# A change to a kernel

A Trainium2 kernel in raw Bass. Each change is traced through the code before it is run; then its result is given, and at the end why.

## The inputs

From the reference program:

~~~python
D_MODEL = 1024
BATCH = 1
SEQ = 512
DEPTH = 1
EPS = 1e-6
N_MOD = 6
CONV_WIDTH = D_MODEL
CONV_KERNEL = 31
MLSTM_HEADS = 4
MLSTM_HEAD_DIM = D_MODEL // MLSTM_HEADS
MLSTM_WIDTH = MLSTM_HEADS * MLSTM_HEAD_DIM
QK_CONV = 4
CHUNK = 64
D_FF = ((8 * D_MODEL + 3 * 256 - 1) // (3 * 256)) * 256
N_GLU = 2 * CONV_WIDTH
N_QK = 2 * MLSTM_WIDTH
N_V = MLSTM_WIDTH
N_O = MLSTM_WIDTH
N_IF = 2 * MLSTM_HEADS
N_MERGE = 2 * D_MODEL
N_IN = N_GLU + N_QK + N_V + N_O + N_IF + N_MERGE
IN_SPLITS = (N_GLU, N_GLU + N_QK, N_GLU + N_QK + N_V, N_GLU + N_QK + N_V + N_O,
             N_GLU + N_QK + N_V + N_O + N_IF)
F_BIAS_OFFSET = N_GLU + N_QK + N_V + N_O + MLSTM_HEADS
DEPTH_2 = 2
N_MIXERS = 3
BLOCK = 128
ROPE_THETA = 500000.0
ROPE_FRAC = 4
NEG_INF = -1e30
A_HEADS = 8
A_QK_DIM = 128
A_ROPE_DIM = A_QK_DIM // ROPE_FRAC
A_NOPE_DIM = A_QK_DIM - A_ROPE_DIM
A_V_DIM = 128
A_KV_RANK = 256
IDX_HEADS = 16
IDX_DIM = 64
TOPK_MAX = 256
B_HEADS = 16
B_KV_HEADS = 4
B_WINDOW = 128
def setup_inputs(seed=0):
    out = dict(first_inputs(seed))
    for name, value in second_inputs(seed + 1).items():
        if name != "x":
            out[name + "_2"] = value
    return out
def setup_inputs(seed=0):
    import zlib
    import numpy as np
    out = dict(_drawn_inputs(seed))
    spreads = {}
    factors = {'conv_dw_b': 5.385,
     'conv_ln_b': 8.0,
     'b_conv_pw': 5.262,
     'qk_conv_b': 8.0,
     'mlstm_norm_g': 3.018,
     'g_mem_2': 8.0,
     'g_final_2': 8.7,
     'a_kv_norm_2': 8.0,
     'b_sinks_2': 30.759,
     'f_conv_b_2': 17.639,
     'g_ffn_2': 8.0}
    for name, (base, spread) in spreads.items():
        noise = np.random.default_rng([zlib.crc32(name.encode()), seed]).standard_normal(out[name].shape)
        drawn = base * np.exp(spread * noise) if base else spread * noise
        out[name] = __import__('jax').numpy.asarray(drawn.astype(out[name].dtype))
    for name, factor in factors.items():
        out[name] = (out[name] * factor).astype(out[name].dtype)
    return out
~~~

## The kernel

This version passes the check below. Parts that the changes do not touch are left out, as marked.

~~~python
from contextlib import ExitStack
import concourse.bass as bass
import concourse.mybir as mybir
import numpy as np
F32 = mybir.dt.float32
F32R = mybir.dt.float32r
I32 = mybir.dt.int32
ACT = mybir.ActivationFunctionType
ALU = mybir.AluOpType
AX = mybir.AxisListType.X
P = 128
T = 512
TB = T // P
D = 1024
DT = D // P
HEADS = 4
KW = 31
QW = 4
# ... lines 19 to 23 left out
IDX_HEADS = 16
# ... lines 25 to 28 left out
OUTSIDE = -3.0e38
CHOSEN = -3.2e38
SLOT = DT * 2 * P
OUT_K = 10
LAST_POOL = 2
# ... lines 34 to 40 stand in the diff
    ("glu", 8), ("qk", 8), ("gates", 1), ("v", 4), ("o", 4),
    ("merge_mlstm", 4), ("merge_conv", 4), ("conv_pw", 4), ("mix_out", 4),
    ("a_mem", 2), *ffn_stages(0), ("a_keys", 1), ("a_idx", 4), ("a_kv", 1), ("a_qmem", 1), ("a_q", 4), ("a_uk", 1), ("a_uv", 1),
    ("a_out", 8), *ffn_stages(1),
    ("b_mem", 2), ("b_q", 4), ("b_k", 1), ("b_v", 1), ("b_qmem", 1), ("b_out", 8), *ffn_stages(2),
# ... lines 46 to 49 left out
def job_table():
    first, loaded, split, before, n, count = {}, {}, [], [], 0, [0, 0]
    for name, jobs in STAGES:
        first[name] = n
        for j in range(jobs):
            count[n % 2] += 16 * PIECES.get(name, 1)
            loaded[n] = count[n % 2]
            before.append(sum(split[n % 2::2]))
# ... lines 58 to 72 left out
def seven_at(k, part, i):
    return k in SEVEN and (0 if part else 2) <= i < PARTS[part][1] // 2
def upper_counts():
    n, at = 1, {}
    def did(*event):
        nonlocal n
# ... lines 79 to 86 stand in the diff
                for e in range(6):
                    did(k, part, 0, e)
            for i in range(tiles // 2):
                if i == 0 and seven_at(k, part, 0):
                    did(k, part, 0, "first")
# ... lines 92 to 94 left out
                if i == part == 0 and k in SEVEN:
                    did(k, "token_sum", 2)
                    did(k, "token_sum", 0)
                if i + 1 < tiles // 2:
                    did(k, part, i + 1, "half")
                if seven_at(k, part, i + 1):
                    did(k, part, i + 1, "first")
                if i == part == 0 and k in SEVEN:
# ... lines 103 to 105 left out
def sum_counts():
    n, at = 4, {}
    for k in SEVEN:
        at[k] = n
        n += 4
        for part, (_, tiles) in enumerate(PARTS):
# ... lines 112 to 114 left out
                    n += 4
                if seven_at(k, part, i) and k == 0:
                    n += 1
                    at[k, part, i, "late"] = n
    return at
# ... lines 120 to 127 stand in the diff
           ("g_last", 8), ("kv_g", 2), ("fconv_w", 2 * FT * 3), ("fconv_b", 2 * FT), ("sinks", B_HEADS),
           ("b_if", 1)]
COL, NCOL = {}, 0
for _name, _n in COLUMNS:
    COL[_name] = NCOL
# ... lines 133 to 142 left out
def constants():
# ... lines 144 to 146 left out
    for name, half, heads in (("rot32", 16, 1), ("rot64", 8, 2)):
        m = np.zeros((P, P))
        for h in range(heads):
            for j in range(half):
                m[64 * h + half + j, 64 * h + j] = -1.0
                m[64 * h + j, 64 * h + half + j] = 1.0
# ... lines 153 to 208 left out
def build(nc, io):
    ctx = ExitStack()
    with ctx:
        def sb(name, shape, dt=F32):
            return ctx.enter_context(nc.sbuf_tensor(name, shape, dt))
        def sem(name):
            return ctx.enter_context(nc.semaphore(name))
        x_at = -(-nc.sbuf_base // 32) * 32
        xT = sb("xT", [P, DT, T])
# ... lines 218 to 261 left out
        rows = region(4, T)
        cum_f, g_row, neg_m, em_row = (rows[0:HEADS, i, :] for i in range(4))
        n_squared = rows[:, 0, 0:P]
        pos_int, ang = probs_t[:, 0, :].bitcast(I32), probs_t[:, 1, :]
        v_tok = xT[:].rearrange("p a b -> p (a b)").rearrange("p (b n) -> p b n", n=D)
# ... lines 267 to 284 left out
        h_split = [split_at("h_hi", [P, DT, T], hT_at), split_region("h_lo", DT, T)]
# ... lines 286 to 288 left out
        mixed_split = h_split
# ... lines 290 to 294 left out
        taken[0] = PROBS_AT
        hid.append(split_region("hid_lo", PARTS[0][1], T))
        memT = region(DT, MEM, at=PROBS_AT + 12 * T)
        mem_squares = arena[:, PROBS_AT:PROBS_AT + DT * MEM]
        HALF, BLOCK = T // 2, DT * P
# ... lines 300 to 309 stand in the diff
            spare = [square_at, square_at + 4 * T]
            if k == 0:
                after = -(-(cons_at + 4 * CON["head_row"]) // 32) * 32
                spare += [rstd_at, cols_at, after, after + 4 * T]
                assert after + 8 * T <= cons_at + 4 * CON["ident"] and T <= COL["final_g"]
            else:
                spare += [in_arena(6 * T), in_arena(7 * T), trig_at, trig_at + 4 * T]
            spare += [in_arena(w_split_at + BLOCK * 4 * FF_PARITY[k] + T * n) for n in range(8)]
            entries[k] = [[split_at(f"entry{k}_{e}_{part}", [P, DT // 2, P], spare[2 * e + part]) for part in range(2)] for e in range(7)]
            entry_sums[k] = [plain_at(f"entry_sum{k}_{e}", [P, DT // 2, P], spare[2 * e + 1]) for e in range(4)]
        RING = 4
# ... lines 321 to 334 left out
        chosen = region(sum(P * (b + 1) for b in range(1, TB)))
# ... lines 336 to 345 left out
        w_split_out = [split_at(f"w_split_out{p}", [P, 2, OUT_K * P], arena_at + 4 * at) for p, at in enumerate((QK_AT + DT * T, PROBS_AT))]
# ... lines 347 to 351 left out
        def tile(t):
            return q_tiles[:, t, :] if t < 8 else key_tiles[:, KEYS.index(t), :] if t in KEYS else idx_tiles[:, t - 9, :]
# ... lines 354 to 363 left out
        S = {n: sem(n) for n in (
# ... lines 365 to 368 left out
            "softplus_then_sums_upper g_turned_then_products decay_ready g_cols_ready nm_ready em_ready "
# ... lines 370 to 373 left out
            "gates_scaled ups_scaled act_gate hid_made conv3_in conv3_ready sums_lower rot_ready rot_cos_ready rot_sin_ready rope_ready k_made k_taken "
# ... lines 375 to 392 left out
        SIZE |= {f"ffn{k}_{what}{part}": n for k in range(3) for part, (_, tiles) in enumerate(PARTS)
                for what, n in (("up", DT * 2 * P), ("down", tiles * P))}
        def block_of(k, m, half):
            return slot(FF_PARITY[k], DT, 2 * P)[:, DT // 2 * half:DT // 2 * (half + 1), m * P:(m + 1) * P]
        def pairs(eng, name, first=0, end=None):
            n0 = FIRST[name]
            assert JOBS[name] % 2 == 0
            with eng.Fori(first, JOBS[name] // 2 if end is None else end) as i:
# ... lines 401 to 418 left out
        NORMS = [("mix", DT, T), ("ffn0", DT, T), ("kv", 2, T), ("last", DT, T)]
        TILES_BEFORE, NORM_NO = {}, {}
        for k, (name, _, _) in enumerate(NORMS):
            NORM_NO[name] = k
# ... lines 423 to 429 stand in the diff
        root = lambda name: rstd if name == "kv" else banks[5]
        def wait_norm(eng, name):
            eng.wait_ge(S["norm_ready"], TILES_BEFORE[name] + NORM_TILES[name][0])
        def norm_act(act, name, src, ready=0):
            tiles, w = NORM_TILES[name]
            for c in range(tiles):
                n = TILES_BEFORE[name] + c
                if ready:
                    act.wait_ge(S["norm_ready"], ready + c + 1)
                if n >= 2:
                    act.wait_ge(S["square_used"], n - 1)
                nc.scalar.activation(square[:, n % 2, 0:w], src[:, c, 0:w], ACT.Square).then_inc(S["square_ready"], 1)
            norm_root(act, name)
        def norm_root(act, name):
            tiles, w = NORM_TILES[name]
            act.wait_ge(S["square_used"], TILES_BEFORE[name] + tiles)
            if TILES_BEFORE[name]:
# ... lines 447 to 453 stand in the diff
                src = banks[6 + n % 2][:]
                if shift is None:
                    ins = nc.scalar.activation(h_split[0][:, c, :], src, ACT.Copy)
# ... lines 457 to 464 stand in the diff
            return col("g_mix", DT + c) if name == "b_mix" else col("g_ffn", c + (DT if name == "ffn2" else 0))
        def down_bank(name, j):
            return banks[2 * one(name, 0)[0] + 1] if name[:3] == "ffn" and j == 1 else banks[2 * one(name, j)[0]]
        def late_upper(act, norm, name, j):
            n = LATE_TILES[norm] + j
            act.wait_ge(S["resid_ready"], n + 1)
            nc.scalar.activation(halves(h_split[0][:, j, :]), plain(down_bank(name, j)[:]), ACT.Identity,
                                 scale=late_gain(norm, j)).then_inc(S["late_hi"], 1)
        def late_squares(act, norm, name, j):
            p, use = one(name, j)
            n = LATE_TILES[norm] + j
            src = plain(down_bank(name, j)[:])
            act.wait_ge(S["late_ready"], n + 1)
            twice = norm == "a_mix"
            if twice:
                if j >= 2:
                    act.wait_ge(S["late_added"], n)
                nc.scalar.activation(halves(square[:, 1, :] if j else banks[6][:]), src, ACT.Square, scale=col("final_g", j)).then_inc(S["late_weighted"], 1)
# ... lines 483 to 485 left out
            nc.scalar.activation(halves(slot_of), src, ACT.Square).then_inc(S["late_square"], 1)
            nc.scalar.activation(halves(xT[:, j, :]), src, ACT.Copy).then_inc(S["late_x"], 1)
        def late_root_act(act, norm):
            act.wait_ge(S["late_mean"], LATE_NO[norm] + 1)
            nc.scalar.activation(banks[5][:], banks[4][:], ACT.Sqrt, bias=con("eps", 1)).then_inc(S["late_sqrt"], 1)
        def late_dve(dve, steps, norm, name, gate=None):
# ... lines 492 to 509 left out
            for j in range(DT):
# ... lines 511 to 514 left out
                if gate is None:
                    ins = nc.vector.tensor_tensor(in_pairs(bank), in_pairs(bank), woven(xT[:, j, :]), ALU.add)
# ... lines 517 to 548 left out
        def norm_dve(dve, steps, name, src, dst, gain, shift=None):
# ... lines 550 to 554 left out
            for c in range(tiles):
# ... lines 556 to 561 left out
                ins.then_inc(S["norm_ready"], 1)
# ... lines 563 to 566 left out
        def norm_dve_split(dve, steps, name, src, gain, shift=None):
# ... lines 568 to 571 left out
            def scaled(c):
                if c >= 2:
                    dve.wait_ge(S["norm_ready"], TILES_BEFORE[name] + c - 1)
                nc.vector.scalar_tensor_tensor(out=banks[6 + c % 2][:], in0=src[:, c, :], scalar=gain(c), in1=root(name)[:],
                                               op0=ALU.mult, op1=ALU.mult).then_inc(S["norm_scaled"], 1)
            def lower(c):
# ... lines 578 to 586 left out
                ins.then_inc(S["norm_ready"], 1)
# ... lines 588 to 592 left out
        def a_groups():
            for hd in range(A_HEADS):
                for b in range(TB):
                    n = (b + 1) * P
                    mask = con("causal_bias") if b == 0 else chosen_at(b)
                    yield dict(b=b, n=n, scores=[(n, tile(hd)[:, b * P:(b + 1) * P], k_heads[:, hd, 0:n])], mask=mask,
                               scale=P ** -0.5, heads=[(0, n)], out=[part[:, hd, :] for part in out_split["a_out"]],
                               sums=[(0, P, [(v_heads[:, j, hd * P:(hd + 1) * P], j * P) for j in range(b + 1)])])
        def mem_groups(k):
            k_mem, v_mem = kv_of_mem[k]
            for t in range(2):
                for b in range(TB):
                    half = lambda e: slice(64 * e, 64 * e + 64)
# ... lines 606 to 609 left out
        def b_groups():
            for t in range(B_HEADS // 2):
                kv = t // 2
                for b in range(TB):
                    first = max(b - 1, 0)
                    n = (b + 1 - first) * P
                    half = lambda e: slice(64 * e, 64 * e + 64)
# ... lines 617 to 650 left out
        halves = lambda x: x.rearrange("p (a b) -> p a b", a=2)
        block = ctx.enter_context(nc.Block())
        @block.sync
        def _(sp):
# ... lines 655 to 657 left out
            def fetch(name, kc, width, pieces, i, u, p):
                for lo, hi, src in pieces:
                    sp.dma_start(slot(p, kc, width)[:, :, lo:hi], src[:, :, 2 * i + u, :]).then_inc(weights_in[p], 16)
# ... lines 661 to 687 left out
            def load_one(name, j, kc, width, pieces):
                p, use = one(name, j)
                slot_free(FIRST[name] + j)
                for lo, hi, src in pieces:
                    sp.dma_start(slot(p, kc, width)[:, :, lo:hi], src).then_inc(weights_in[p], 16)
# ... lines 693 to 708 left out
            for c in range(DT):
                sp.dma_start(ada_first[c], io["w_ada_first"][c]).then_inc(ada_first_in[c], 16)
                if c == 0:
                    src, dst, half = first_glu
# ... lines 713 to 776 left out
        def _(pe):
# ... lines 778 to 849 left out
            def seven_products(k, part, i):
                name, unit = f"ffn{k}_up{part}", (k, part, i)
# ... lines 852 to 1199 left out
            def attend(k, fill, early):
# ... lines 1201 to 1216 left out
                def sums(g):
                    pe.wait_ge(S["at_copied"], g0 + g + 1)
                    unit, b = divmod(g0 + g, TB)
# ... lines 1220 to 1287 left out
            def dots(first, end):
                for k in range(first, end):
                    t, b = DOTS[k]
                    pe.wait_ge(S["rope_ready"], 10 if k >= LATE_DOTS else 2 + t + 1)
                    for e in range(2):
# ... lines 1293 to 1295 left out
                        half = slice(64 * e, 64 * e + 64)
# ... lines 1297 to 1340 left out
            for n in range(2 * TB):
                b, half = divmod(n, 2)
# ... lines 1343 to 1413 left out
        def _(act):
# ... lines 1415 to 1477 left out
            def take_rows(c):
# ... lines 1479 to 1481 left out
                nc.scalar.activation(ada_rows[:, c % 2, :], banks[3][:, 0:2 * P], ACT.Copy).then_inc(S["ada_rows_copied"], 1)
# ... lines 1483 to 1489 left out
            def split_halves(name, j):
# ... lines 1491 to 1495 left out
                for lo, ready in ((0, S["half_upper"]), (size // 2, hi_ready[p])):
                    nc.scalar.activation(w_split[p][:, 0, lo:lo + size // 2], slot(p, 1, size)[:, 0, lo:lo + size // 2], ACT.Copy).then_inc(ready, 1)
            load_ada(0)
            act.wait_ge(S["half_in"], 32)
            for hd in range(HEADS):
                nc.scalar.activation(ada_sums[:, 0:2 * P], v_bias[:, hd * 2 * P:(hd + 1) * 2 * P], ACT.Copy,
                                     scale=-1.0 / (2 * P), accum_out=small[:, 80 + hd:81 + hd]).then_inc(S["vbias_sums"], 1)
                act.wait_ge(S["vbias_sums"], hd + 1)
            def begin_ada(k):
# ... lines 1505 to 1507 left out
                nc.scalar.activation(banks[6][:], ada_ring[k % 2][:, 0, :], ACT.Copy, scale=silu_c[:, 0:1]).then_inc(S["ada_begun"], 1)
            def take_ada(k):
# ... lines 1510 to 1512 left out
                nc.scalar.activation(ada_sums, banks[6][:], ACT.Copy).then_inc(S["ada_copied"], 1)
# ... lines 1514 to 1518 left out
            def begin_conv(pair):
                for c in (2 * pair, 2 * pair + 1):
# ... lines 1521 to 1524 left out
                    nc.scalar.activation(banks[4 + c % 2][:], conv(c), ACT.Identity, bias=col("dw_b", c),
                                         scale=dw_w[:, c, KW - 1:KW]).then_inc(S["conv_begun"], 1)
            def take_conv(pair):
                for c in (2 * pair, 2 * pair + 1):
                    act.wait_ge(S["conv_ready"], c + 1)
                    nc.scalar.activation(conv(c), banks[4 + c % 2][:], ACT.Copy).then_inc(S["conv_taken"], 1)
# ... lines 1531 to 1542 left out
            for j in range(8):
# ... lines 1544 to 1546 left out
                nc.scalar.activation(halves(sig[:, p, :]), plain(banks[2 * p + 1][:]), ACT.Sigmoid, bias=col("b_glu", 8 + j)).then_inc(S["sig_ready"], 1)
# ... lines 1548 to 1555 left out
            for j in range(8):
# ... lines 1557 to 1561 left out
                for m in range(2):
                    t = 2 * j + m
                    nc.scalar.activation(halves(qk[:, t, QW - 1:]), plain(banks[2 * p + m][:]), ACT.Identity, bias=col("b_qk", t)).then_inc(S["qk_raw"], 1)
                for m in range(2):
                    t = 2 * j + m
                    act.wait_ge(S["qk_raw"], t + 1)
                    nc.scalar.activation(banks[2 * p + m][:], banks[2 * p + m][:], ACT.Identity, bias=qk_bb[:, t:t + 1],
                                         scale=qk_w[:, t, QW - 1:QW]).then_inc(S["conv4_begun"], 1)
# ... lines 1570 to 1583 left out
            last = nc.scalar.activation(halves(logf), plain(banks[2 * p][32:32 + HEADS, :]), ACT.Identity,
                                        bias=cols[32:32 + HEADS, COL["b_if"]:COL["b_if"] + 1])
# ... lines 1586 to 1591 left out
            nc.scalar.activation(soft, soft, ACT.Ln, bias=1.0).then_inc(S["softplus_then_sums_upper"], 1)
            for j in range(4):
# ... lines 1594 to 1600 left out
                for b in range(TB):
                    nc.scalar.activation(o_gate[:, b, 0:2 * P], banks[2 * p + b // 2][:, (b % 2) * 2 * P:(b % 2 + 1) * 2 * P],
                                         ACT.Copy, scale=-1.0 / (2 * P), accum_out=small[:, 64 + TB * j + b:65 + TB * j + b]).then_inc(S["v_sums_ready"], 1)
                if j == 2:
                    act.wait_ge(S["nm_ready"], 2)
                    nc.scalar.activation(em_row, em_row, ACT.Exp, scale=2.0).then_inc(S["em_ready"], 1)
                    act.wait_ge(S["g_turned_then_products"], 1)
                    nc.scalar.activation(small[:, 0:TB * HEADS], banks[7][:, 0:TB * HEADS], ACT.Copy).then_inc(S["g_cols_ready"], 1)
            split_job(slot_after(FIRST["v"] + 3))
            act.wait_ge(S["v_sums_ready"], TB * HEADS)
            def take_tile(k):
# ... lines 1612 to 1617 left out
                if name == "o":
                    nc.scalar.activation(halves(o_gate[:, k, :]), plain(banks[m][:]), ACT.Sigmoid, bias=col("b_o", k)).then_inc(S["tile_free"], 1)
                    if m:
                        act.sem_inc(bank_free[p], 1)
                else:
                    nc.scalar.activation(banks[m][:], banks[m][:], ACT.Sigmoid, bias=col("b_merge", k)).then_inc(S["gate_sig"], 1)
                if m:
                    split_job(FIRST[name] + j + 2)
            def take_head(hd):
                act.wait_ge(S["num_ready"], hd + 1)
                for e in range(2):
                    nc.scalar.activation(qk[:, 2 * hd + e, QW - 1:], banks[2 + e][:], ACT.Copy).then_inc(S["num_taken"], 1)
# ... lines 1630 to 1654 left out
            nc.scalar.activation(square[:, 0, 0:P], banks[4][:, 0:P], ACT.Copy).then_inc(S["rows_ready"], 1)
            for c in range(DT):
# ... lines 1657 to 1662 left out
                nc.scalar.activation(xT[:, c, :], conv(c), ACT.Square).then_inc(S["ln_square"], 1)
            def conv_gates(j):
                p = started("merge_conv", j)
                for m in range(2):
                    last = nc.scalar.activation(halves(conv_gate[:, 2 * j + m, :]), plain(banks[2 * p + m][:]), ACT.Sigmoid, bias=col("b_merge", 2 * j + m))
# ... lines 1668 to 1670 left out
            nc.scalar.activation(square[:, 1, 0:P], banks[5][:, 0:P], ACT.Sqrt, bias=con("eps", 1)).then_inc(S["rows_ready"], 1)
            def activated(c):
                act.wait_ge(S["ln_scaled"], c + 1)
                nc.scalar.activation(conv(c), conv(c), ACT.Silu, bias=col("ln_b", c)).then_inc(S["ln_ready"], 1)
            def conv_upper(c):
                act.wait_ge(S["ln_ready"], c + 1)
                nc.scalar.activation(conv_split[0][:, c, :], conv(c), ACT.Copy).then_inc(S["conv_hi_ready"], 1)
# ... lines 1678 to 1684 left out
            def mixed_upper(j):
                p = started("conv_pw", j)
                for m in range(2):
                    act.wait_ge(S["mixed_ready"], 2 * j + m + 1)
                    nc.scalar.activation(halves(mixed_split[0][:, 2 * j + m, :]), plain(banks[2 * p + m][:]), ACT.Copy).then_inc(S["mixed_hi_ready"], 1)
# ... lines 1690 to 1695 left out
            nc.scalar.activation(square[:, 0, 0:MEM // 4], banks[5][:, 0:MEM // 4], ACT.Sqrt, bias=con("eps", 1)).then_inc(S["rows_ready"], 1)
# ... lines 1697 to 1701 left out
            act.dma_start(xT[:].rearrange("p a b -> p (a b)"), io["x"]).then_inc(S["x_then_odd_rot_in"], 16)
            for m in range(2):
                act.wait_ge(S["mixed_ready"], 7 + m)
                nc.scalar.activation(halves(mixed_split[0][:, 6 + m, :]), plain(banks[2 * p + m][:]), ACT.Copy).then_inc(S["mixed_hi_ready"], 1)
            act.wait_ge(S["x_then_odd_rot_in"], 16)
            def sum_uppers(k, part, i):
                for e, made in enumerate((1, 3, 4, 4)):
                    act.wait_ge(S["angle_then_sum_ready"], SUMS[k, part, i] + made)
                    nc.scalar.activation(entries[k][e][0][:], entry_sums[k][e], ACT.Copy).then_inc(S["softplus_then_sums_upper"], 1)
            def block_uppers(k, part, i):
                n = FIRST[f"ffn{k}_up{part}"] + 2 * i
                act.wait_ge(weights_in[n % 2], LOADED[n])
                act.wait_ge(product_done[n % 2], slot_before(n) // 2 + 1)
                for e, block in ((4, (0, 0)), (5, (0, 1)), (6, (1, 1))):
                    nc.scalar.activation(entries[k][e][0][:], block_of(k, *block), ACT.Copy).then_inc(S["softplus_then_sums_upper"] if e < 6 else hi_ready[n % 2], 1)
# ... lines 1717 to 1738 stand in the diff
                    name, down = f"ffn{k}_up{part}", f"ffn{k}_down{part}"
                    w3, b3 = conv3_of(max(k, 1), t0, tiles)
                    def conv_or_gate(t, p, use):
                        n = FT * k + t0 + t
                        act.wait_ge(product_done[p], use + 1)
                        if k:
                            act.wait_ge(S["gates_scaled"], n - FT + 1)
                            nc.scalar.activation(up_acc[:, p, :], banks[4 + p][:], ACT.Identity, bias=b3[:, t, :],
                                                 scale=w3[:, t, 2:3]).then_inc(S["conv3_in"], 1)
# ... lines 1748 to 1751 left out
                    def gate_and_upper(t, p, first=None):
# ... lines 1753 to 1759 left out
                        nc.scalar.activation(hid[0][:, t, :], banks[2 * p][:], ACT.Copy).then_inc(S["hid_hi_ready"], 1)
                    for i in range(tiles // 2):
# ... lines 1762 to 1772 left out
                        if i == part == 0 and k in SEVEN:
# ... lines 1774 to 1777 left out
                        if i + 1 < tiles // 2:
# ... lines 1779 to 1782 left out
                            nc.scalar.activation(w_split[p][:, 0, first], raw[:, first], ACT.Copy).then_inc(S["softplus_then_sums_upper"], 1)
                            conv_or_gate(2 * i + 1, p, use)
                            nc.scalar.activation(w_split[p][:, 0, second], raw[:, second], ACT.Copy).then_inc(hi_ready[p], 1)
# ... lines 1786 to 1789 left out
                        if i == part == 0 and k in SEVEN:
# ... lines 1791 to 1800 left out
                if k == 2:
                    split_ahead(f"ffn2_down{LAST}", squares("last"), True)
                    act.wait_ge(S["square_used"], TILES_BEFORE["last"] + DT)
                    nc.scalar.activation(rstd[:, 0:P], banks[4][:, 0:P], ACT.Sqrt, bias=con("eps", 1)).then_inc(S["root_ready"], 1)
                    for c in range(LAST_POOL):
                        nc.scalar.activation(xT[:, c, :], xT[:, c, :], ACT.Copy, scale=col("g_last", c)).then_inc(S["mixed_ready"], 1)
                    act.wait_ge(S["rows_spread"], SPREADS + 2)
                    nc.scalar.activation(square[:, 0, :], banks[6][:], ACT.Copy).then_inc(S["rows_ready"], 1)
                    for c in range(LAST_POOL):
                        act.wait_ge(S["pool_tiles"], DT + TB - 1 + c + 1)
                        act.dma_start(io["out"].rearrange("(c p) t -> p c t", p=P)[:, c, :], xT[:, c, :]).then_inc(S["out_written"], 16)
# ... lines 1812 to 1834 left out
            def partner_rows(dst, src):
                for lo in (0, 8):
                    for head in (0, 64):
                        act.dma_start(dst[head + lo:head + lo + 8], src[head + 8 - lo:head + 16 - lo]).then_inc(S["rot_ready"], 16)
            def partner_halves(dst, src, landed):
                for lo in (0, 16):
                    act.dma_start(dst[lo:lo + 16], src[16 - lo:32 - lo]).then_inc(landed, 16)
# ... lines 1842 to 1854 left out
            def attend(k, output):
# ... lines 1856 to 1868 left out
                def copies(g):
# ... lines 1870 to 1874 left out
                    nc.scalar.activation(probs_turned[:, n % 3, 0:w], banks[6 + n % 2][:, 0:w], ACT.Copy).then_inc(S["at_copied"], 1)
                def outputs(g):
                    n = g0 + g
                    act.wait_ge(S["at_sums"], n + 1)
                    nc.scalar.activation(groups[g]["out"][0], unit_bank(n // TB)[:], ACT.Copy).then_inc(S["at_out"], 1)
# ... lines 1880 to 1891 left out
            def raw_rows(copies, ready):
                for dst, src in copies:
                    nc.scalar.activation(halves(dst), plain(src), ACT.Copy).then_inc(S["raw_ready"], 1)
                act.wait_ge(S["raw_ready"], ready)
# ... lines 1896 to 1903 left out
            nc.scalar.activation(small[:, 0:TB * IDX_HEADS], banks[3][:, 0:TB * IDX_HEADS], ACT.Copy,
                                 scale=(IDX_HEADS * 64) ** -0.5).then_inc(S["w_idx_ready"], 1)
# ... lines 1906 to 1910 left out
            for j in range(4):
# ... lines 1912 to 1919 left out
                if j:
                    first, end = ((0, 10), (10, 20), (20, 36))[j - 1]
# ... lines 1922 to 1932 left out
            act.wait_ge(S["square_used"], TILES_BEFORE["kv"] + 2)
            nc.scalar.activation(square[:, 0, 0:P], banks[0][:, 0:P], ACT.Sqrt, bias=con("eps", 1)).then_inc(S["root_ready"], 1)
            split_job(slot_after(FIRST["a_qmem"]))
            wait_norm(act, "kv")
            for c in range(2):
                nc.scalar.activation(kv_split[0][:, c, :], kv_low[:, c, :], ACT.Copy).then_inc(S["half_upper"], 1)
# ... lines 1939 to 1956 left out
            for hd in range(A_HEADS):
# ... lines 1958 to 1961 left out
                nc.scalar.activation(halves(k_heads[:, hd, :]), plain(k_bank(hd)[:]),
                                     ACT.Copy).then_inc(S["k_taken"] if hd < A_HEADS - 1 else bank_free[p], 1)
# ... lines 1964 to 1967 left out
            for n in range(2 * TB):
                b, half = divmod(n, 2)
# ... lines 1970 to 2005 left out
            for b in range(TB):
                last = nc.scalar.activation(halves(v_groups[:, b, :]), plain(banks[2 * p + b // 2][:, (b % 2) * 2 * P:(b % 2 + 1) * 2 * P]), ACT.Copy,
                                            scale=small[:, 104 + b:105 + b])
# ... lines 2009 to 2018 left out
        def _(dve):
# ... lines 2020 to 2129 left out
            def gate_rows():
# ... lines 2131 to 2137 left out
                dve.wait_ge(S["softplus_then_sums_upper"], 1)
# ... lines 2139 to 2295 left out
            def residual(name, tiles, gate=None, norm=None):
                def turn(i, u, p, use):
                    dve.wait_ge(product_done[p], use + 1)
                    for m in range(tiles):
                        t = tiles * (2 * i + u) + m
                        if gate is None:
                            bank = down_bank(name, u) if isinstance(i, int) and i == 0 else banks[2 * p + m]
                            last = nc.vector.tensor_tensor(halves(xT[:, t, :]), halves(xT[:, t, :]), plain(bank[:]), ALU.add)
                        else:
                            g = mod[:, gate * DT:(gate + 1) * DT].rearrange("p (a b) -> p a b", b=1)[:, t, :]
                            last = nc.vector.scalar_tensor_tensor(out=halves(xT[:, t, :]), in0=plain(banks[2 * p + m][:]), scalar=g, in1=halves(xT[:, t, :]),
                                                                  op0=ALU.mult, op1=ALU.add)
                    last.then_inc(bank_free[p], 1)
                if norm is None:
# ... lines 2310 to 2312 left out
                def add(i, odd):
                    for m in range(tiles):
                        c = odd * tiles + m
                        n = i * (2 * tiles) + (TILES_BEFORE[norm] + c)
                        dve.wait_ge(S["square_ready"], n + 1)
                        dve.wait_ge(S["square_used"], n)
                        if isinstance(i, int) and i == 0 and c == 0:
                            dve.wait_ge(S["norm_ready"], TILES_BEFORE[norm])
# ... lines 2321 to 2332 left out
            residual("mix_out", 2, 2, "ffn0")
            wait_emptied(dve, "mix_out")
            norm_dve_split(dve, steps, "ffn0", xT, lambda c: modg[:, 1, c:c + 1], lambda c: mod[:, 3 * DT + c:3 * DT + c + 1])
# ... lines 2336 to 2342 left out
                                        ALU.subtract).then_inc(S["hid_ready"], 1)
                dve.wait_ge(S["hid_ready"], n + 3)
                dve.sem_inc(bank_free[p], 1)
            def token_sums_made(k):
                def sum_of(j, a, b):
# ... lines 2348 to 2356 stand in the diff
                sum_of(1, 1, 0)
                made(3)
                sum_of(3, 3, 1)
            def sum_of_blocks(k, e, a, b, op):
                nc.vector.tensor_tensor(entry_sums[k][e], a, b, op).then_inc(S["angle_then_sum_ready"], 1)
            def three_sums(k, part, i):
                n = FIRST[f"ffn{k}_up{part}"] + 2 * i
                dve.wait_ge(weights_in[n % 2], LOADED[n])
                before = UNITS.index((k, part, i)) - 1
                if before >= 0:
                    dve.wait_ge(S["g_turned_then_products"], PRODUCTS[UNITS[before]] + 1)
# ... lines 2368 to 2375 left out
            def early_sums(k, part, i):
                first, sums = up_gate[:, 1 - FF_PARITY[k], :], up_gate[:, FF_PARITY[k], :]
                dve.wait_ge(S["softplus_then_sums_upper"], UPPER[k, part, i, "first"])
# ... lines 2379 to 2398 left out
            def up_part(k, part, turn):
                name, tiles = f"ffn{k}_up{part}", PARTS[part][1]
                for i in range(tiles // 2):
                    following = (k, part, i + 1) if seven_at(k, part, i + 1) else None
                    unit = seven_at(k, part, i)
                    if unit and i == 0:
                        early_sums(k, part, 0)
                    if following:
                        three_sums(*following)
                        if unit:
# ... lines 2409 to 2417 left out
            def down_sums(k, part, gate=None):
                name = f"ffn{k}_down{part}"
                for j in range(DT):
                    p, use = one(name, j)
                    dve.wait_ge(product_done[p], use + 1)
                    src = plain(down_bank(name, j)[:])
# ... lines 2424 to 2464 left out
            def turned(n, t, rows, slot, table, out, landed):
                dve.wait_ge(S["rot_ready"], landed)
                nc.vector.tensor_tensor(out[0:rows, :], rot_sin[0:rows, slot, :], table[0:rows, :], ALU.mult).then_inc(S["rot_sin_ready"], 1)
                dve.wait_ge(S["rot_sin_ready"], n + 1)
                nc.vector.tensor_tensor(tile(t)[0:rows, :], tile(t)[0:rows, :], out[0:rows, :], ALU.add).then_inc(S["rope_ready"], 1)
# ... lines 2470 to 2528 left out
            def latent_norm():
                dve.wait_ge(S["rows_spread"], HEADS + 5)
                for c in range(2):
                    nc.vector.scalar_tensor_tensor(out=kv_low[:, c, :], in0=kv_low[:, c, :], scalar=col("kv_g", c), in1=banks[0][:],
                                                   op0=ALU.mult, op1=ALU.mult).then_inc(S["norm_ready"], 1)
# ... lines 2534 to 2536 left out
            def attend(k, early=None):
                g0, groups = GROUPS_BEFORE[k], ATTENTION[k] + ATTENTION[k + 1]
                def logits(g):
# ... lines 2540 to 2548 left out
                    for e, (lo, keys) in enumerate(grp["heads"]):
                        src, out = score_bank(n, e)[:, 0:keys], probs[:, n % RING, lo:lo + keys]
                        mask, op = (grp["mask"], ALU.add) if grp["mask"] is not None else (con("zero", 1).to_broadcast([P, keys]), ALU.add)
                        ins = nc.vector.tensor_tensor_reduce(out=out, in0=src, in1=mask, scale=-grp["scale"], scalar=-NEG, op0=op, op1=ALU.min,
                                                             accum_out=stat(n, e))
# ... lines 2554 to 2624 left out
            def turn_queries(first, end):
                for t in range(first, end):
                    dve.wait_ge(*q_landed(t // 2))
                    rows = rot_q(t // 2)[0:32, t % 2, :]
                    nc.vector.tensor_tensor(rows, rows, banks[4][0:32, :], ALU.mult).then_inc(S["rot_sin_ready"], 1)
# ... lines 2630 to 2669 left out
            for c in range(LAST_POOL, DT):
                nc.vector.scalar_tensor_tensor(out=xT[:, c, :], in0=xT[:, c, :], scalar=col("g_last", c), in1=banks[5][:],
                                               op0=ALU.mult, op1=ALU.mult).then_inc(S["norm_ready"], 1)
        @block.gpsimd
        def _(pool):
# ... lines 2675 to 2694 left out
            def entry_lowers(k, part, i):
                n = FIRST[f"ffn{k}_up{part}"] + 2 * i
                for e, block in enumerate((None, None, None, None, (0, 0), (0, 1), (1, 1))):
                    hi, lo = entries[k][e]
                    if e < 6:
                        pool.wait_ge(S["softplus_then_sums_upper"], UPPER[k, part, i, e])
                    else:
                        pool.wait_ge(hi_ready[n % 2], SPLITS_BEFORE[n] + 1)
                    nc.gpsimd.tensor_tensor(lo[:], block_of(k, *block) if block else entry_sums[k][e], hi[:].bitcast(F32),
                                            ALU.subtract).then_inc(S["sums_lower"] if e < 6 else lo_ready[n % 2], 1)
            def token_lower(k, j):
                pool.wait_ge(S["softplus_then_sums_upper"], UPPER[k, "token_sum", j])
                nc.gpsimd.tensor_tensor(token_sums[j][1][:], token_plain[j], token_sums[j][0][:].bitcast(F32), ALU.subtract).then_inc(S["sums_lower"], 1)
            def lower_in_halves(k, part, i):
                n = FIRST[f"ffn{k}_up{part}"] + 2 * i + 1
                p, half = n % 2, SLOT // 2
                raw = slot(p, 1, SLOT)[:, 0, :]
                pool.wait_ge(S["softplus_then_sums_upper"], UPPER[k, part, i, "half"])
                nc.gpsimd.tensor_tensor(w_split[p][:, 1, 0:half], raw[:, 0:half], w_split[p][:, 0, 0:half].bitcast(F32), ALU.subtract)
# ... lines 2714 to 2719 stand in the diff
                        if seven_at(k, part, i):
# ... lines 2721 to 2726 stand in the diff
                        if i:
# ... lines 2728 to 2733 stand in the diff
                    split_weights(f"ffn{k}_down{part}")
            def lower_job(name, j, pieces=1):
                n = FIRST[name] + j
                lower_weights(name, n % 2, SPLITS_BEFORE[n], pieces)
            def lower_halves(name, j, nth):
                p, size = one(name, j)[0], SIZE[name]
                pool.wait_ge(S["half_upper"], nth)
                half = size // 2
                raw = slot(p, 1, size)[:, 0, :]
                nc.gpsimd.tensor_tensor(w_split[p][:, 1, 0:half], raw[:, 0:half], w_split[p][:, 0, 0:half].bitcast(F32),
                                        ALU.subtract).then_inc(S["half_lower"], 1)
                pool.wait_ge(hi_ready[p], SPLITS_BEFORE[FIRST[name] + j] + 1)
                nc.gpsimd.tensor_tensor(w_split[p][:, 1, half:size], raw[:, half:size], w_split[p][:, 0, half:size].bitcast(F32),
# ... lines 2747 to 2891 left out
            for c in range(LAST_POOL):
                pool.wait_ge(S["mixed_ready"], DT + c + 1)
                nc.gpsimd.tensor_tensor(xT[:, c, :], xT[:, c, :], square[:, 0, :], ALU.mult).then_inc(S["pool_tiles"], 1)
# ... lines 2895 to 2937 left out
~~~

## The check

Each version is built for the chip and then run in the instruction-level simulator with its race detector on. The run must end, and the outputs must be finite and agree with the reference within bounds. A version can fail by a data race, a semaphore race, a deadlock, NaN or inf, wrong values, a read of memory that it has not written, or a refusal by the build. The simulator fills memory that was never written with NaN and refuses most reads of bytes that still belong to an earlier tile.

## Change 1, to the kernel above

~~~diff
--- before.py
+++ after.py
@@ -34,7 +34,7 @@
 SPREADS = 5 + HEADS
 PARTS = ((0, 8), (8, 8), (16, FT - 16))
 LAST = len(PARTS) - 1
-SEVEN = (2,)
+SEVEN = (0, 1, 2)
 def ffn_stages(k):
     return [(f"ffn{k}_{what}{part}", jobs) for part, (_, n) in enumerate(PARTS) for what, jobs in (("up", n), ("down", DT))]
 STAGES = [
@@ -79,8 +79,8 @@
         n += 1
         at[event] = n
     for k in range(3):
-        if k in SEVEN:
-            for c in range(2 if k else DT):
+        if k and k in SEVEN:
+            for c in range(2):
                 did(k, "tokens", c)
         for part, (_, tiles) in enumerate(PARTS):
             if seven_at(k, part, 0):
@@ -120,8 +120,7 @@
 UPPER, SUMS = upper_counts(), sum_counts()
 UNITS = [(k, part, i) for k in SEVEN for part in range(len(PARTS)) for i in range(PARTS[part][1] // 2) if seven_at(k, part, i)]
 PRODUCTS = {unit: 1 + 2 * n for n, unit in enumerate(UNITS)}
-LOWER = {unit: 4 * (SEVEN.index(unit[0]) + 1) + 6 * n for n, unit in enumerate(UNITS)}
-LOWER |= {k: 4 * n + 6 * sum(unit[0] < k for unit in UNITS) for n, k in enumerate(SEVEN)}
+LOWER = {unit: 2 * (0 in SEVEN) + 4 * (SEVEN.index(unit[0]) + 1) + 6 * n for n, unit in enumerate(UNITS)}
 COLUMNS = [("b_ada", 48), ("c", 8), ("norm_mix_g", 8), ("b_glu", 16), ("b_qk", 16), ("b_o", 8), ("b_merge", 16),
            ("dw_w", DT * KW), ("dw_b", 8), ("ln_g", 8), ("ln_b", 8), ("b_pw", 8), ("qk_w", 16 * QW), ("qk_b", 16),
            ("mlstm_g", 8), ("norm_ffn_g", 8), ("spare", 24), ("final_g", 8), ("g_mix", 16), ("g_ffn", 16), ("g_mem", 8),
@@ -300,10 +299,13 @@
         in_arena = lambda at: arena_at + 4 * at
         hid_end = [at + PARTS[0][1] * T for at in (QK_AT, PROBS_AT)]
         token_hi_at = [in_arena(hid_end[0] + BLOCK * n) for n in range(4)]
-        token_lo_at = [in_arena(at) for at in (2 * T, 4 * T, hid_end[1], hid_end[1] + BLOCK)]
+        token_lo_at = [in_arena(at) for at in (2 * T, hid_end[1] + BLOCK, 4 * T, hid_end[1])]
         plain_at = lambda name, shape, at: nc.alloc_sbuf_tensor_at(name, shape, F32, offset=at)[:]
         token_sums = [[split_at(f"token_sum{j}_{part}", [P, DT, P], (token_hi_at, token_lo_at)[part][j]) for part in range(2)] for j in range(4)]
-        token_plain = [plain_at(f"token_plain{j}", [P, DT, P], token_lo_at[j]) for j in range(4)]
+        token_halves = [plain_at(f"token_half{n}", [P, 2, DT, P], token_lo_at[j]) for n, j in enumerate((0, 3))]
+        token_plain = [token_halves[n][:, half] for n, half in ((0, 0), (1, 1), (0, 1), (1, 0))]
+        token_rows = lambda x: x.rearrange("p (a n b) -> p n a b", a=2, n=2)
+        tokens_of = lambda c: token_halves[c // (DT // 2)][:, :, 2 * (c % (DT // 2)):2 * (c % (DT // 2)) + 2, :]
         FF_PARITY = [FIRST[f"ffn{k}_up0"] % 2 for k in range(3)]
         entries, entry_sums = {}, {}
         for k in SEVEN:
@@ -423,7 +425,6 @@
             TILES_BEFORE[name] = sum(t for _, t, _ in NORMS[:k])
         SPLIT_TILES_BEFORE = {name: k * DT for k, name in enumerate(("mix", "ffn0"))}
         LATE_TILES = {name: k * DT for k, name in enumerate(("a_mix", "ffn1", "b_mix", "ffn2"))}
-        TOKEN_BLOCK = {(0, 0): 0, (0, 1): 2, (1, 1): 1, (1, 0): 3}
         LATE_NO = {name: k for k, name in enumerate(LATE_TILES)}
         AFTER_FFN = ("a_mix", "b_mix", "last")
         NORM_TILES = {name: (t, w) for name, t, w in NORMS}
@@ -447,7 +448,7 @@
                 act.wait_ge(S["norm_ready"], TILES_BEFORE[name])
             out = root(name)[:, 0:w]
             nc.scalar.activation(out, banks[4][:, 0:w], ACT.Sqrt, bias=con("eps", 1)).then_inc(S["root_ready"], 1)
-        def norm_split(act, name, shift=None, first=0, end=DT, also=None):
+        def norm_split(act, name, shift=None, first=0, end=DT):
             for c in range(first, end):
                 n = SPLIT_TILES_BEFORE[name] + c
                 act.wait_ge(S["norm_scaled"], n + 1)
@@ -457,8 +458,6 @@
                 else:
                     ins = nc.scalar.activation(h_split[0][:, c, :], src, ACT.Identity, bias=shift(c))
                 ins.then_inc(S["norm_hi"], 1)
-                if also:
-                    also(c, src)
         def late_gain(name, c):
             if name == "a_mix":
                 return modg[:, 0, c:c + 1]
@@ -1717,22 +1716,13 @@
             def first_product(k, part, i):
                 act.wait_ge(S["g_turned_then_products"], PRODUCTS[k, part, i] + 1)
                 nc.scalar.activation(up_gate[:, 1 - FF_PARITY[k], 0:HALF], banks[6][:, 0:HALF], ACT.Copy).then_inc(S["softplus_then_sums_upper"], 1)
-            def token_copies(c, scale=None, shift=None, src=None):
-                for n in range(2):
-                    block = token_plain[TOKEN_BLOCK[c // (DT // 2), n]][:, 2 * (c % (DT // 2)):2 * (c % (DT // 2)) + 2, :]
-                    rows = halves(xT[:, c, :] if src is None else src)[:, :, n * P:(n + 1) * P]
-                    if shift is None:
-                        last = nc.scalar.activation(block, rows, ACT.Copy, scale=scale)
-                    else:
-                        last = nc.scalar.activation(block, rows, ACT.Identity, bias=shift)
-                return last
             def token_upper(k, j):
                 act.wait_ge(S["angle_then_sum_ready"], SUMS[k] + 4)
                 nc.scalar.activation(token_sums[j][0][:], token_plain[j], ACT.Copy).then_inc(S["softplus_then_sums_upper"], 1)
             def ffn(k):
                 if k and k in SEVEN:
                     for c in range(DT):
-                        last = token_copies(c, scale=late_gain(f"ffn{k}", c))
+                        last = nc.scalar.activation(tokens_of(c), token_rows(xT[:, c, :]), ACT.Copy, scale=late_gain(f"ffn{k}", c))
                         if c % 4 == 3:
                             last.then_inc(S["softplus_then_sums_upper"], 1)
                 for part, (t0, tiles) in enumerate(PARTS):
@@ -2348,9 +2338,10 @@
                     nc.vector.tensor_tensor(token_plain[j], token_plain[a], token_plain[b], ALU.subtract).then_inc(S["angle_then_sum_ready"], 1)
                 def made(n):
                     dve.wait_ge(S["angle_then_sum_ready"], SUMS[k] + n)
-                dve.wait_ge(S["softplus_then_sums_upper"], UPPER[k, "tokens", 0 if k else 3])
+                ready = lambda n: (S["softplus_then_sums_upper"], UPPER[k, "tokens", n]) if k else (S["sums_lower"], n + 1)
+                dve.wait_ge(*ready(0))
                 sum_of(0, 2, 0)
-                dve.wait_ge(S["softplus_then_sums_upper"], UPPER[k, "tokens", 1 if k else 7])
+                dve.wait_ge(*ready(1))
                 made(1)
                 sum_of(2, 1, 2)
                 made(2)
@@ -2714,6 +2705,12 @@
                 pool.wait_ge(hi_ready[p], SPLITS_BEFORE[n] + 1)
                 nc.gpsimd.tensor_tensor(w_split[p][:, 1, half:], raw[:, half:], w_split[p][:, 0, half:].bitcast(F32),
                                         ALU.subtract).then_inc(lo_ready[p], 1)
+            def whole_tokens(first, end):
+                for c in range(first, end):
+                    pool.wait_ge(S["norm_ready"], TILES_BEFORE["ffn0"] + c + 1)
+                    last = nc.gpsimd.tensor_tensor(tokens_of(c), token_rows(h_split[0][:, c, :].bitcast(F32)), token_rows(h_split[1][:, c, :].bitcast(F32)), ALU.add)
+                    if c % 4 == 3:
+                        last.then_inc(S["sums_lower"], 1)
             def ffn(k):
                 for part, (_, tiles) in enumerate(PARTS):
                     for i in range(tiles // 2):
@@ -2721,6 +2718,8 @@
                             entry_lowers(k, part, i)
                         else:
                             lower_job(f"ffn{k}_up{part}", 2 * i)
+                        if k == part == 0 and i == 1 and k in SEVEN:
+                            whole_tokens(4, DT)
                         if part == 0 and i == 1 and k in SEVEN:
                             token_lower(k, 2)
                             token_lower(k, 0)
@@ -2728,6 +2727,8 @@
                             lower_in_halves(k, part, i)
                         else:
                             lower_job(f"ffn{k}_up{part}", 1)
+                            if k == part == 0 and k in SEVEN:
+                                whole_tokens(0, 4)
                         if part == 0 and i == 1 and k in SEVEN:
                             token_lower(k, 1)
                             token_lower(k, 3)
~~~

### Trace

1. The hunks in order.
- `SEVEN` grows from `(2,)` to `(0, 1, 2)`, so the seven-product path now runs for k = 0 and 1. This touches `UNITS`, `PRODUCTS`, `SUMS`, `entries[0]` and `entries[1]`.
- `upper_counts`: there are no "tokens" events for k = 0 and two each for k = 1, 2 (semaphore `softplus_then_sums_upper`).
- `LOWER` gains an offset of 2 on `sums_lower`, and the keys `LOWER[k]` are removed.
- `token_lo_at` is reordered. `token_plain` becomes halves of two tensors `token_half0/1` of shape [P, 2, 8, 128]. `token_rows` and `tokens_of` are new.
- `TOKEN_BLOCK`, `also` and `token_copies` are removed.
- ScalarE now issues one activation per c into `tokens_of(c)`.
- VectorE `token_sums_made` waits on `sums_lower` when k = 0.
- GpSimd gains `whole_tokens`, which adds the upper and lower parts of `h_split` into `tokens_of(c)`.

2. Addresses. T = 512 and BLOCK = 1024 words. Let H = `hid_end[1]`. Then `token_lo_at` = [1024, H+1024, 2048, H].
- `token_half0` starts at `token_lo_at[0]` = 1024 and spans 2048 words. Half 0 lies at 1024 and half 1 at 2048.
- `token_half1` starts at `token_lo_at[3]` = H. Half 0 lies at H and half 1 at H+1024.
- `token_plain[0]` = (0,0) lies at 1024, `[1]` = (1,1) at H+1024, `[2]` = (0,1) at 2048, `[3]` = (1,0) at H.

Each `token_plain[j]` matches `token_lo_at[j]`, so `token_lower` still writes `token_sums[j][1]` in place over `token_plain[j]`. The four addresses are the same set as before, so no new space is taken.

3. Block mapping. `tokens_of(c)` is `token_halves[c // 4][:, n, 2(c%4):2(c%4)+2, :]`.
- For c < 4, n = 0 goes to `token_plain[0]` and n = 1 to `token_plain[2]`. The old table had (0,0):0 and (0,1):2.
- For c ≥ 4, n = 0 goes to `token_plain[3]` and n = 1 to `token_plain[1]`. The old table had (1,0):3 and (1,1):1.
- `token_rows` splits t as a·256 + n·128 + b. The old `halves(...)[:, :, n*P:(n+1)*P]` read the same columns.

Both operands are [P, 2, 2, 128] with fp32 elements in SBUF. c = 0 fills rows 0:2, c = 3 rows 6:8 and c = 7 rows 6:8 of the second tensor. All 8 rows of each block are written before `sum_of` reads them.

4. Operands of `whole_tokens`. GpSimd reads `h_split[0]` and `h_split[1]` bitcast to F32 and writes `tokens_of(c)`. All three are SBUF tensors made by `split_at`, `split_region` and `plain_at`, so the PSUM ban on GpSimd is not met. The value is hi + lo, which rebuilds the normed and shifted h that the removed `also` path copied.

Is it ordered after its writers? `NORMS` gives `TILES_BEFORE["ffn0"]` = 8, so c = 0 waits for `norm_ready` ≥ 9 and c = 7 for ≥ 16. `lower(c)` in `norm_dve_split` ends with `ins.then_inc(S["norm_ready"], 1)`. Its wait on `norm_hi` is in left-out lines.

5. Counts on `sums_lower`. `whole_tokens(0, 4)` increments once at c = 3 and `whole_tokens(4, DT)` once at c = 7.

GpSimd order for k = 0, part 0:
- i = 0: `seven_at(0,0,0)` is false (it needs i ≥ 2). The engine runs `lower_job`, `lower_job`, then `whole_tokens(0,4)`, giving value 1.
- i = 1: `lower_job`, then `whole_tokens(4,8)` gives 2. `token_lower` 2 and 0 give 3 and 4. `token_lower` 1 and 3 give 5 and 6.
- i = 2: `entry_lowers` starts from 6, and `LOWER[(0,0,2)]` = 2 + 4 + 0 = 6.
- For k = 1 the base is 2 + 8 + 6n, with n the number of units of k = 0. This agrees with 2 + 4 + 6n + 4.

`ready(0)` = 1 covers blocks 0 and 2 for `sum_of(0, 2, 0)`. `ready(1)` = 2 covers blocks 1 and 3. Only GpSimd increments this semaphore in the printed lines, so each value has a single source. Any remaining use of `LOWER[k]` would be in left-out lines.

6. Is there a cycle through GpSimd? `whole_tokens(4,8)` follows `lower_job("ffn0_up0", 2)`, which needs ScalarE's upper split of job 2. ScalarE's `token_upper` waits for `SUMS[0] + 4`, and that needs `ready(1)`. A deadlock follows if ScalarE reaches `token_upper` before it splits job 2, or if the split needs a VectorE step placed after `token_sums_made`.

`upper_counts` puts "token_sum" 2 and 0 in trip i = 0, ahead of the `(k, part, 1, "half")` event, which belongs to job 3. Job 2 is therefore split before or around that point. Lines 1762 to 1777, which fix its place, are left out, and so is the call site of `token_sums_made`. No cycle is shown by printed lines.

7. Does arena 1024 to 3072 hold live data when GpSimd writes it for k = 0? The only wait is `norm_ready` ≥ 9, which comes after `wait_emptied(dve, "mix_out")`. Phase-one users of the region are therefore finished.

For k = 1, ScalarE's copies carry no wait of their own. They overwrite `token_sums[j][1]`, which PE read throughout ffn0. Many job waits on `product_done` lie between the two, since the whole of mixer a runs there. The same holds from k = 1 to k = 2. Whether H to H+2048 overlaps a live cross-attention tensor depends on left-out allocations.

8. The k = 0 spare list is newly live. It is `square`, `rstd`, `cols_at` and `after`.
- Entry e uses `spare[2e]` and `spare[2e+1]`. Entry 1's lower part and `entry_sums[0][1]` cover `cols` words 0 to 511.
- `T <= COL["final_g"]` protects only the columns from `final_g` on. Below it sit `b_ada` through `norm_ffn_g` and `spare`.
- The sum 48+8+8+16+16+8+16+248+8+8+8+8+64+16+8+8+24 is 520, which is at least 512, so the assert holds. Those columns feed the first mixer and `modg`, and all are used before ffn0.
- Entry 2 covers constants between `head_row` and `ident`. A later reader of those constants through `cons` would find them overwritten. The constant table and `CON` are left out, so neither that risk nor the assert can be evaluated.

9. Shared counters. With k = 0 in `SEVEN`, `sum_counts` adds a "late" event per unit. Its producer lies in left-out lines 2379 to 2398. `UPPER` starts at n = 1 after the `Ln` increment, and k = 0 has no ScalarE token copy (`if k and k in SEVEN`). This matches the edited count. For k = 1, c = 3 and c = 7 increment, giving the two "tokens" events.

10. Weighing. Every printed count, address and mapping closes. The riskiest new access is GpSimd's `whole_tokens` write into `token_half0/1` and VectorE's read of it. The write is closed by `pool.wait_ge(S["norm_ready"], TILES_BEFORE["ffn0"] + c + 1)` and the read by `dve.wait_ge(*ready(0))` and `ready(1)`.

What remains open, all in left-out lines, ranks as follows:
- a race or overwrite in the newly live k = 0 and k = 1 spare regions;
- the possible cycle of step 6;
- rounding growth from seven-product sums in three layers.

The printed lines show no certain fault, so the forecast is a pass.

Verdict before the run: it passes the check (chance of passing: 52 in 100).

### Result

The version passed the check. It also gave the right result on a Trainium2 chip.

## Why change 1 passed

A near version read memory that it had not written, or went out of bounds:

~~~text
RuntimeError: Attempt to read data for sbuf tensor token_plain2_67 (id: 39) accessed memory that's potentially conflicting with
  - token_half0_69 (line 303, 
~~~

From that version to this one:

~~~diff
--- before.py
+++ after.py
@@ -303,6 +303,6 @@
         plain_at = lambda name, shape, at: nc.alloc_sbuf_tensor_at(name, shape, F32, offset=at)[:]
         token_sums = [[split_at(f"token_sum{j}_{part}", [P, DT, P], (token_hi_at, token_lo_at)[part][j]) for part in range(2)] for j in range(4)]
-        token_plain = [plain_at(f"token_plain{j}", [P, DT, P], token_lo_at[j]) for j in range(4)]
         token_halves = [plain_at(f"token_half{n}", [P, 2, DT, P], token_lo_at[j]) for n, j in enumerate((0, 3))]
+        token_plain = [token_halves[n][:, half] for n, half in ((0, 0), (1, 1), (0, 1), (1, 0))]
         token_rows = lambda x: x.rearrange("p (a n b) -> p n a b", a=2, n=2)
         tokens_of = lambda c: token_halves[c // (DT // 2)][:, :, 2 * (c % (DT // 2)):2 * (c % (DT // 2)) + 2, :]
~~~

The change moves the writers of the token blocks to new tensors. `whole_tokens` on GpSimd and the ScalarE copy both write `tokens_of(c)`, a view of `token_half0` or `token_half1`. The readers `sum_of`, `token_upper` and `token_lower` still use `token_plain[j]`. This line keeps them consistent:

`token_plain = [token_halves[n][:, half] for n, half in ((0, 0), (1, 1), (0, 1), (1, 0))]`

Each `token_plain[j]` is then a view of the tensor that was written, and it starts at `token_lo_at[j]`: arena words 1024, `hid_end[1] + BLOCK`, 2048, `hid_end[1]`.

The near version kept `plain_at(f"token_plain{j}", [P, DT, P], token_lo_at[j])`, four separate tensors over the same bytes. `token_plain2` at word 2048 is half 1 of `token_half0`, the pair in the message. The refused read is likely `sum_of(0, 2, 0)` for k = 0, the first printed reader of `token_plain[2]`, which follows `whole_tokens(0, 4)`.

The rule is the simulator's, taken from the check and the message: most reads under one tensor of bytes last written under another are refused. That `plain_at` line also stood in the kernel before the change, where `token_copies` wrote the blocks under the name `token_plain`. The addresses are the same in both versions, so the near version is likely harmless on a chip (not run).

The trace in hindsight. Steps 2, 3 and 5 hold: addresses, block mapping and `sums_lower` counts (1, 2, then 6) all recount correctly, as does the 520 of step 8. Step 1 noted that `token_plain` became halves of `token_half0/1`, but no step named this as what makes the reads legal; step 10 closed them by semaphores alone.

Step 7 is false in "The only wait is `norm_ready` ≥ 9": c = 0 to 3 wait for 9, 10, 11 and 12. Its conclusion stands. Step 8's list of the k = 0 spare regions is incomplete: it leaves out the eight addresses at `w_split_at`, which hold entries 3 to 6.

Steps 4, 6, 7, 8 and 9 rested on left-out lines; "Job 2 is therefore split before or around that point" was a guess. The passing runs showed no cycle, spare-region clash or excess rounding.

To carry over. When a change gives SBUF bytes a new `alloc_sbuf_tensor_at` tensor for its writers, check that every later reader, up to the next write of those bytes under another name, uses a view of that same tensor. Equal addresses under an older name do not satisfy the simulator.
